# A change to a kernel

A Trainium2 kernel in Tile for eight cores. Each change is traced through the code before it is run; then its result is given, and at the end why.

## The inputs

From the reference program:

~~~python
D_MODEL = 1024
BATCH = 1
SEQ = 256
DEPTH = 1
HEAD_DIM = D_MODEL // 16
N_FOX_HEADS = 8
N_MOBA_HEADS = 8
FOX_WIDTH = N_FOX_HEADS * HEAD_DIM
MOBA_WIDTH = N_MOBA_HEADS * HEAD_DIM
IN_COLS = 3 * FOX_WIDTH + N_FOX_HEADS + 3 * MOBA_WIDTH + 2 * D_MODEL
Q_BLOCK = 128
MOBA_BLOCK = 256
MOBA_TOPK = 3
MOBA_Q_CHUNK = 32
PEER_HEADS = 8
PEER_N_KEYS = 128
PEER_N_EXPERTS = PEER_N_KEYS * PEER_N_KEYS
PEER_TOPK = 16
PEER_QUERY_DIM = 256
PEER_HALF = PEER_QUERY_DIM // 2
PEER_TOKEN_CHUNK = 128
EPS = 1e-6
NEG = -1e30
kernel_name = "hybrid_fox_moba_peer_adaln_block"
_drawn_inputs = setup_float32
def setup_float32(seed: int = 0) -> dict:
    key = jax.random.key(0)
    ks = jax.random.split(key, 20)
    D = D_MODEL
    nrm = lambda k, shape, s: jax.random.normal(k, shape, jnp.float32) * s
    return {
        "x": nrm(ks[0], (BATCH, SEQ, D), 1.0),
        "c": nrm(ks[1], (BATCH, D), 1.0),
        "w_ada": nrm(ks[2], (DEPTH, D, 6 * D), D ** -0.5),
        "b_ada": nrm(ks[3], (DEPTH, 6 * D), 0.02),
        "norm1_g": 1.0 + nrm(ks[4], (DEPTH, D), 0.05),
        "w_in": nrm(ks[5], (DEPTH, D, IN_COLS), D ** -0.5),
        "b_fgate": jnp.linspace(1.0, 4.0, N_FOX_HEADS, dtype=jnp.float32)[None, :] + nrm(ks[6], (DEPTH, N_FOX_HEADS), 0.1),
        "fox_q_g": 1.0 + nrm(ks[7], (DEPTH, HEAD_DIM), 0.05),
        "fox_k_g": 1.0 + nrm(ks[8], (DEPTH, HEAD_DIM), 0.05),
        "moba_q_g": 1.0 + nrm(ks[9], (DEPTH, HEAD_DIM), 0.05),
        "moba_k_g": 1.0 + nrm(ks[10], (DEPTH, HEAD_DIM), 0.05),
        "w_up_fox": nrm(ks[11], (DEPTH, FOX_WIDTH, D), FOX_WIDTH ** -0.5),
        "w_up_moba": nrm(ks[12], (DEPTH, MOBA_WIDTH, D), MOBA_WIDTH ** -0.5),
        "w_out": nrm(ks[13], (DEPTH, D, D), D ** -0.5),
        "norm2_g": 1.0 + nrm(ks[14], (DEPTH, D), 0.05),
        "w_peer_q": nrm(ks[15], (DEPTH, D, PEER_HEADS * PEER_QUERY_DIM), D ** -0.5),
        "peer_sub_keys": nrm(ks[16], (DEPTH, PEER_HEADS, 2, PEER_N_KEYS, PEER_HALF), PEER_HALF ** -0.5),
        "peer_u": nrm(ks[17], (DEPTH, PEER_N_EXPERTS, D), D ** -0.5),
        "peer_v": nrm(ks[18], (DEPTH, PEER_N_EXPERTS, D), (PEER_HEADS * PEER_TOPK) ** -0.5),
    }
def setup_float32(seed=0):
    import zlib
    import numpy as np
    out = dict(_drawn_inputs(seed))
    spreads = {}
    factors = {'b_ada': 3.555,
     'norm1_g': 3.81,
     'fox_q_g': 8.0,
     'fox_k_g': 8.0,
     'moba_q_g': 8.0,
     'moba_k_g': 8.0,
     'norm2_g': 7.963}
    for name, (base, spread) in spreads.items():
        noise = np.random.default_rng([zlib.crc32(name.encode()), seed]).standard_normal(out[name].shape)
        drawn = base * np.exp(spread * noise) if base else spread * noise
        out[name] = jnp.asarray(drawn.astype(out[name].dtype))
    for name, factor in factors.items():
        out[name] = (out[name] * factor).astype(out[name].dtype)
    return out
def setup_inputs():
    return {k: jnp.asarray(v).astype(jnp.bfloat16) for k, v in setup_float32(0).items()}
~~~

## The kernel

This version passes the check below.

~~~python
import concourse.bass as bass
from concourse import mybir
F32 = mybir.dt.float32
BF = mybir.dt.bfloat16
U32 = mybir.dt.uint32
AL = mybir.AluOpType
ACT = mybir.ActivationFunctionType
AX = mybir.AxisListType
GROUPS = [list(range(8))]
ALL = ("core_a", "core_b", "hbm")
def input_shard_spec():
    return {
        "c": (None, ALL),
        "w_ada": (None, ALL, None),
        "w_up_fox": (None, None, ALL),
        "w_up_moba": (None, None, ALL),
        "w_out": (None, ALL, None),
        "b_fgate": (None, ALL),
        "w_peer_q": (None, None, ALL),
        "peer_sub_keys": (None, ALL, None, None, None),
        "peer_u": (None, ALL, None),
        "peer_v": (None, ALL, None),
    }
def kernel(tc, ins, outs):
    nc = tc.nc
    P = nc.gpsimd
    def dep(later, earlier, sync=True):
        cls = mybir.DependencyClass.Sync if sync else mybir.DependencyClass.NoSync
        tc.add_manual_dep(later.ins, earlier.ins.name, mybir.DependencyInfo(cls, mybir.DependencyReason.DATA),
                          reason="order")
    class InOrder:
        def __init__(self, engine):
            self.engine, self.last = engine, None
        def __getattr__(self, name):
            f = getattr(self.engine, name)
            if name in ("partition_id", "dma_start"):
                return f
            def call(*a, **k):
                i = f(*a, **k)
                if self.last is not None:
                    dep(i, self.last, sync=False)
                self.last = i
                return i
            return call
    V, S, T = InOrder(nc.vector), InOrder(nc.scalar), InOrder(nc.tensor)
    mm = T.matmul
    def exchange(dst, src, pat, kind):
        with tc.collective(replica_groups=GROUPS, shared_outs=[dst], sems=1) as cc:
            (r,) = cc.sems
            inc = cc.remote_dma_broadcast_einops(dst, src, remote_sem=r, **{kind: pat})
            cc.wait_inc(r, inc, acquire=[dst])
    def gather(dst, src):
        exchange(dst, src, "R p f -> S p R f", "repeat")
    def alltoall(dst, src):
        exchange(dst, src, "R p S f -> S p R f", "rearrange")
    with tc.sbuf_pool(name="sb", bufs=1) as sb, tc.psum_pool(name="ps", bufs=6) as psp, \
            tc.psum_pool(name="pr", bufs=2) as psr:
        shared = {"wa2": "s2", "wt": "s2", "wa1": "s3", "gs0": "s3", "xr": "s4", "gs1": "s4",
                  "junk": "s5", "h2": "s5", "hh": "s6", "oa0": "s6", "hl": "s7", "oa1": "s7", "wg": "s8", "ob0": "s8",
                  "wi": "s9", "ob1": "s9", "ya": "s10", "y0_s": "s10", "xo_s": "s11", "y0_r": "s11"}
        def tile(name, shape, dt=F32):
            return sb.tile(shape, dt, name=name, tag=shared.get(name, name))
        def bank(name, dt=F32, pool=psp):
            n = 512 if dt == F32 else 1024
            return pool.tile([128, n], dt, name=name, tag="bank")
        last_act = [S.preload_act_table_set("natural_log_exp_and_others")]
        def act(*a, **k):
            i = S.activation(*a, **k)
            dep(i, last_act[0], sync=False)
            return i
        def switch(name, prev):
            i = S.preload_act_table_set(name)
            dep(i, prev, sync=False)
            last_act[0] = i
            return i
        win = ins["w_in"][0]
        last_load = []
        def load(out, in_, after=None):
            i = nc.sync.dma_start(out=out, in_=in_)
            if last_load:
                dep(i, last_load[-1], sync=False)
            last_load.append(i)
            if after is not None:
                dep(i, after)
            return i
        cc_ = tile("cc", [128, 1], BF)
        S.dma_start(out=cc_[:], in_=ins["c"][0].rearrange("(p o) -> p o", o=1))
        vec = tile("vec", [64, 128], BF)
        S.dma_start(out=vec[0:8, :], in_=ins["norm1_g"][0].rearrange("(k p) -> k p", p=128))
        S.dma_start(out=vec[8:16, :], in_=ins["norm2_g"][0].rearrange("(k p) -> k p", p=128))
        S.dma_start(out=vec[16:64, :], in_=ins["b_ada"][0].rearrange("(k p) -> k p", p=128))
        brow = tile("brow", [128, 1], BF)
        V.memset(brow[:], 0.0)
        xr = tile("xr", [128, 2, 1024], BF)
        load(xr[:, 0], ins["x"][0, 0:128])
        wa1 = tile("wa1", [128, 2048], BF)
        load(wa1[:], ins["w_ada"][0, :, 0:2048])
        load(xr[:, 1], ins["x"][0, 128:256])
        pid = nc.sync.partition_id()
        pidv = V.partition_id()
        wi = tile("wi", [128, 8, 385], BF)
        def load_wi(j, o, after=None):
            return load(wi[:, :, j * 64:(j + 1) * 64],
                        win[:, bass.ds(pid * 64 + o, 64)].rearrange("(k p) c -> p k c", p=128), after)
        for j, o in enumerate((0, 1544)):
            load_wi(j, o)
        ones_w = tile("ones_w", [128, 256], BF)
        V.memset(ones_w[:], 1.0)
        def warm(n):
            pw_ = bank("warm", pool=psr)
            for i in range(n):
                mm(pw_[:, 0:256], ones_w[:, 0:128], ones_w[:], start=True, stop=True)
        warm(18)
        ones_b = tile("ones_b", [128, 128], BF)
        ident = tile("ident", [128, 128], BF)
        V.memset(ones_b[:], 1.0)
        P.affine_select(out=ident[:], in_=ones_b[:], pattern=[[1, 128]], base=0, channel_multiplier=-1,
                        compare_op=AL.is_equal, fill=0.0)
        gvec = tile("gvec", [2, 128], BF)
        slopes = tile("slopes", [128, 8])
        for r in range(8):
            P.memset(slopes[:, r:r + 1], 8.0 * 2.0 ** -(r + 1))
        alib = tile("alib", [128, 256], BF)
        kpos = tile("kpos", [1, 256])
        P.iota(kpos[:], pattern=[[1, 256]], base=0, channel_multiplier=0, allow_small_or_imprecise_dtypes=True)
        P.memset(alib[:], 0.0)
        eps = tile("eps", [128, 1])
        V.memset(eps[:], 1e-6)
        bones = tile("bones", [128, 128])
        V.memset(bones[:], 0.0)
        V.memset(bones[0:64, 0:64], 1.0)
        V.memset(bones[64:128, 64:128], 1.0)
        V.tensor_scalar(alib[0:1, :], kpos[:], slopes[0:1, bass.ds(pidv, 1)], None, AL.mult)
        ones_f = tile("ones_f", [128, 128])
        P.memset(ones_f[:], 1.0)
        identf = tile("identf", [128, 128])
        P.affine_select(out=identf[:], in_=ones_f[:], pattern=[[1, 128]], base=0, channel_multiplier=-1,
                        compare_op=AL.is_equal, fill=0.0)
        tri = tile("tri", [128, 256])
        P.memset(tri[:, 128:256], 1.0)
        P.affine_select(out=tri[:, 0:128], in_=ones_f[:], pattern=[[1, 128]], base=0, channel_multiplier=-1,
                        compare_op=AL.is_ge, fill=0.0)
        negm = tile("negm", [128, 128], BF)
        zer = tile("zer", [128, 128])
        P.memset(zer[:], 0.0)
        P.affine_select(out=negm[:], in_=zer[:], pattern=[[-1, 128]], base=0, channel_multiplier=1,
                        compare_op=AL.is_ge, fill=-1e30)
        iota = tile("iota", [128, 128, 16], BF)
        iok = tile("iok", [128, 16, 16], BF)
        P.iota(iota[:], pattern=[[1, 128], [0, 16]], base=0, channel_multiplier=0, allow_small_or_imprecise_dtypes=True)
        P.iota(iok[:], pattern=[[0, 16], [1, 16]], base=0, channel_multiplier=0, allow_small_or_imprecise_dtypes=True)
        ec = tile("ec", [128, 1])
        act(ec[:], cc_[:], ACT.Exp, scale=-1.0)
        V.tensor_scalar_add(ec[:], ec[:], 1.0)
        V.reciprocal(ec[:], ec[:])
        V.tensor_tensor(ec[:], ec[:], cc_[:], AL.mult)
        sc = tile("sc", [128, 2], BF)
        V.tensor_copy(sc[:, 0:1], ec[:])
        V.tensor_tensor(sc[:, 1:2], ec[:], sc[:, 0:1], AL.subtract)
        def modulation(name, w, n):
            pm = bank(f"pm{name}")
            for j in range(n):
                i_ = mm(pm[:, 2 * j:2 * j + 2], w[:, j * 128:(j + 1) * 128], sc[:], start=(j == 0), stop=(j == n - 1))
            mp = tile(f"mp{name}", [128, n])
            i_ = V.tensor_reduce(mp[:], pm[:, 0:2 * n].rearrange("p (j two) -> p j two", two=2), AX.X, AL.add)
            mg = tile(f"mg{name}", [128, 8, n])
            gather(mg[:], mp[:])
            return mg, i_
        def total(name, mg, n):
            m = tile(f"m{name}", [128, n])
            V.tensor_reduce(m[:], mg[:].rearrange("p r j -> p j r"), AX.X, AL.add)
            return m
        junk = tile("junk", [128, 1024], BF)
        rst = tile("rst", [128, 2])
        xn = []
        dgh = [tile(f"dgh{b}", [128, 128], BF) for b in range(2)]
        dgl = [tile(f"dgl{b}", [128, 128], BF) for b in range(2)]
        def rms(b):
            o = slice(b, b + 1)
            act(junk[:], xr[:, b], ACT.Square, accum_out=rst[:, o])
            act(rst[:, o], rst[:, o], ACT.Ln, scale=1.0 / 1024, bias=eps[:])
            act(rst[:, o], rst[:, o], ACT.Exp, scale=-0.5)
        def diagonal(b):
            o = slice(b, b + 1)
            V.tensor_scalar(dgh[b][:], ident[:], rst[:, o], None, AL.mult)
            V.scalar_tensor_tensor(dgl[b][:], ident[:], rst[:, o], dgh[b][:], AL.mult, AL.subtract)
        def scaled(b):
            for g in range(2):
                px = bank(f"px{b}{g}")
                for i in range(4):
                    k = 4 * g + i
                    for n_, dg in ((0, dgh[b]), (1, dgl[b])):
                        mm(px[:, i * 128:(i + 1) * 128], xr[:, b, k * 128:(k + 1) * 128], dg[:], start=(n_ == 0), stop=(n_ == 1))
                    xn.append(px[:, i * 128:(i + 1) * 128])
        rms(0)
        diagonal(0)
        ms1, mod_mm = modulation("1", wa1, 16)
        scaled(0)
        rms(1)
        pvt = bank("pvt", BF)
        T.transpose(pvt[:, 0:64], vec[0:64, :], ident[0:64, 0:64])
        vt = tile("vt", [128, 64])
        V.tensor_copy(vt[:], pvt[:, 0:64])
        bvt = vt[:, 16:64]
        warm(10)
        gg = tile("gg", [128, 1])
        def gains():
            pgt = bank("pgt", BF, pool=psr)
            T.transpose(pgt[:, 0:2], gvec[:], ident[0:2, 0:2])
            V.tensor_copy(gt[:], pgt[:, 0:2])
            V.tensor_tensor(gg[:], gt[:, 0:1], gt[:, 1:2], AL.mult)
        gt = tile("gt", [128, 2])
        load_wi(2, 512, after=mod_mm)
        for j, o in ((3, 2056), (4, 1024), (5, 2568)):
            load_wi(j, o)
        load(wi[:, :, 384:385], win[:, bass.ds(pid + 1536, 1)].rearrange("(k p) c -> p k c", p=128))
        for row, lo, nm in ((0, 0, "fox_q_g"), (0, 64, "moba_q_g"), (1, 0, "fox_k_g"), (1, 64, "moba_k_g")):
            load(out=gvec[row:row + 1, lo:lo + 64], in_=ins[nm][:, :])
        load(out=brow[0:1, :], in_=ins["b_fgate"][:, :])
        m1 = total("1", ms1, 16)
        a1 = tile("a1", [128, 8])
        sh1 = tile("sh1", [128, 8])
        bhl = tile("bhl", [128, 8, 2], BF)
        V.tensor_tensor(a1[:], m1[:, 8:16], bvt[:, 8:16], AL.add)
        V.tensor_tensor(sh1[:], m1[:, 0:8], bvt[:, 0:8], AL.add)
        V.scalar_tensor_tensor(a1[:], a1[:], 1.0, vt[:, 0:8], AL.add, AL.mult)
        V.tensor_copy(bhl[:, :, 0], sh1[:])
        V.tensor_scalar(dgh[1][:], ident[:], rst[:, 1:2], None, AL.mult)
        V.tensor_tensor(bhl[:, :, 1], sh1[:], bhl[:, :, 0], AL.subtract)
        V.scalar_tensor_tensor(dgl[1][:], ident[:], rst[:, 1:2], dgh[1][:], AL.mult, AL.subtract)
        scaled(1)
        hh = tile("hh", [128, 2, 8, 128], BF)
        hl = tile("hl", [128, 2, 8, 128], BF)
        def split(b, ks=(0, 4, 1, 5, 2, 6, 3, 7)):
            for k in ks:
                act(hh[:, b, k, :], xn[8 * b + k], ACT.Copy, scale=a1[:, k:k + 1])
                V.scalar_tensor_tensor(hl[:, b, k, :], xn[8 * b + k], a1[:, k:k + 1], hh[:, b, k, :], AL.mult, AL.subtract)
        split(0)
        uT = tile("uT", [128, 8, 2048], BF)
        wg = tile("wg", [128, 8, 2, 128], BF)
        for j in range(2):
            load(wg[:, :, j, :], win[:, bass.ds(pid * 128 + 3080 + j * 1024, 128)].rearrange("(k p) c -> p k c", p=128))
        wup = tile("wup", [128, 8, 128], BF)
        load(wup[0:64], ins["w_up_fox"][0].rearrange("(h p) c -> p h c", p=64))
        load(wup[64:128], ins["w_up_moba"][0].rearrange("(h p) c -> p h c", p=64))
        wo = tile("wo", [128, 1024], BF)
        load(wo[:], ins["w_out"][0])
        xw = tile("xw", [32, 1024], BF)
        for b in range(2):
            load(xw[b * 16:(b + 1) * 16, :], ins["x"][0, bass.ds(pid * 16 + b * 128, 16)])
        wa2 = tile("wa2", [128, 4096], BF)
        kr = tile("kr", [128, 2, 128], BF)
        wq = tile("wq", [128, 8, 256], BF)
        vv = tile("vv", [128, 16, 1024], BF)
        def load_v(i, after=None, src="peer_v"):
            return load(vv[:, 2 * i:2 * i + 2, :],
                        ins[src][0, i * 256:(i + 1) * 256, :].rearrange("(a p) d -> p a d", p=128), after)
        load(wa2[:], ins["w_ada"][0, :, 2048:6144])
        load_v(0, None, "peer_u")
        bcol = tile("bcol", [128, 3])
        fbias = tile("fbias", [128, 1])
        def qk_bias():
            pbias = bank("pbias", pool=psr)
            for j in range(2):
                for k in range(8):
                    mm(pbias[:, 2 * j:2 * j + 2], wi[:, k, j * 128:(j + 1) * 128], bhl[:, k, :],
                       start=(j == 0 and k == 0), stop=(j == 1 and k == 7))
            V.tensor_reduce(bcol[:, 0:2], pbias[:, 0:4].rearrange("p (j two) -> p j two", two=2), AX.X, AL.add)
        def value_bias():
            pvb = bank("pvb", pool=psr)
            for k in range(8):
                mm(pvb[:, 0:2], wi[:, k, 256:384], bhl[:, k, :], start=(k == 0), stop=False)
            for c in range(2):
                for k in range(8):
                    mm(pvb[:, 16:17], bhl[:, k, c:c + 1].to_broadcast([128, 128]), wi[:, k, 384:385], start=False, stop=False)
            mm(pvb[:, 16:17], ones_b[:], brow[:], start=False, stop=True)
            V.tensor_reduce(bcol[:, 2:3], pvb[:, 0:2], AX.X, AL.add)
            V.tensor_copy(fbias[:], pvb[:, 16:17])
        qkn = tile("qkn", [128, 2, 256])
        qkb = tile("qkb", [128, 2, 256])
        sqk = tile("sqk", [128, 2, 256])
        rqk = tile("rqk", [128, 2, 256])
        vs = tile("vs", [128, 2, 128], BF)
        fz = tile("fz", [128, 2])
        fa = tile("fa", [128, 2])
        lf = tile("lf", [128, 2])
        pz, pv = {}, {}
        def project_qk(b, between=()):
            between = dict(between)
            pz[b] = bank(f"pz{b}")
            for n, k in enumerate((0, 4, 1, 5, 2, 6, 3, 7)):
                for h_ in (hh, hl):
                    for j in range(2):
                        mm(pz[b][:, j * 128:(j + 1) * 128], wi[:, k, j * 128:(j + 1) * 128], h_[:, b, k, :],
                           start=(n == 0 and h_ is hh and j == 0), stop=(n == 7 and h_ is hl and j == 1))
                if n in between:
                    between[n]()
        def project_f(b):
            pv[b] = bank(f"pv{b}")
            for h_ in (hh, hl):
                for k in range(8):
                    mm(pv[b][:, 128:129], h_[:, b, k, :], wi[:, k, 384:385], start=(h_ is hh and k == 0), stop=(h_ is hl and k == 7))
        def project_v(b):
            for k in range(8):
                mm(pv[b][:, 0:128], hh[:, b, k, :], wi[:, k, 256:384], start=(k == 0), stop=(k == 7))
        def squares(b):
            for j in range(2):
                act(sqk[:, b, j * 128:(j + 1) * 128], pz[b][:, j * 128:(j + 1) * 128], ACT.Square, bias=bcol[:, j:j + 1])
            V.tensor_scalar(qkb[:, b, 0:128], pz[b][:, 0:128], bcol[:, 0:1], gg[:, 0:1], AL.add, AL.mult)
            V.tensor_scalar(qkb[:, b, 128:256], pz[b][:, 128:256], bcol[:, 1:2], None, AL.add)
        def normalise(b):
            pn = bank(f"pn{b}", pool=psr)
            mm(pn[:, 0:256], bones[:], sqk[:, b], start=True, stop=True)
            return pn
        def rsqrt(b, pn):
            act(rqk[:, b], pn[:, 0:256], ACT.Ln, scale=1.0 / 64, bias=eps[:])
            act(rqk[:, b], rqk[:, b], ACT.Exp, scale=-0.5)
        def scale_qk(b):
            V.tensor_tensor(qkn[:, b], qkb[:, b], rqk[:, b], AL.mult)
        def forget(b):
            o = slice(b, b + 1)
            V.tensor_tensor(fz[:, o], pv[b][:, 128:129], fbias[:], AL.add)
            V.scalar_tensor_tensor(fa[:, o], fz[:, o], -1.0, fz[:, o], AL.mult, AL.min)
            act(fa[:, o], fa[:, o], ACT.Exp)
            act(fa[:, o], fa[:, o], ACT.Ln, bias=1.0)
            V.tensor_scalar(fz[:, o], fz[:, o], 0.0, None, AL.min)
            V.tensor_tensor(lf[:, o], fa[:, o], fz[:, o], AL.subtract)
            V.tensor_scalar(lf[:, o], lf[:, o], 8.0, None, AL.mult)
        pb = tile("pb", [128, 2, 384], BF)
        pe = tile("pe", [128, 2, 384])
        pt = tile("pt", [128, 2, 384], BF)
        y_own = tile("y_own", [128, 2, 128], BF)
        ya = tile("ya", [128, 2, 8, 128], BF)
        rz = tile("rz", [128, 2, 2])
        pss = {}
        def scores(q):
            n = (128, 256)[q]
            pss[q] = [bank(f"s{q}{h}", pool=psp if q else psr)[:, 0:n] for h in range(2)]
            mm(pss[q][1], ones_b[:], alib[:, 0:n], start=True, stop=False)
            mm(pss[q][0], lf[:, 0:1].to_broadcast([128, 128]), tri[:, 0:n], start=True, stop=False)
            if q:
                mm(pss[q][0][:, 128:256], lf[:, 1:2].to_broadcast([128, 128]), tri[:, 0:128], start=False, stop=False)
            for h in range(2):
                mm(pss[q][h][:, n - 128:n], ident[:], negm[:], start=False, stop=False)
            for h in range(2):
                r_ = slice(64 * h, 64 * h + 64)
                for kb in range(q + 1):
                    mm(pss[q][h][:, kb * 128:(kb + 1) * 128], qkn[r_, q, 0:128], qkn[r_, kb, 128:256],
                       start=False, stop=(kb == q))
        def softmax(q):
            c0, n = ((0, 128), (128, 256))[q]
            mx = tile(f"mx{q}", [128, 2])
            nm = tile(f"nm{q}", [128, 2])
            zs = tile(f"zs{q}", [128, 2])
            for h in range(2):
                V.tensor_reduce(mx[:, h:h + 1], pss[q][h], AX.X, AL.max)
                V.tensor_scalar(nm[:, h:h + 1], mx[:, h:h + 1], -0.125, None, AL.mult)
                i_ = act(pe[:, h, c0:c0 + n], pss[q][h], ACT.Exp, scale=0.125, bias=nm[:, h:h + 1],
                         accum_out=zs[:, h:h + 1])
            for h in range(2):
                V.reciprocal(rz[:, q, h:h + 1], zs[:, h:h + 1])
                V.tensor_scalar(pb[:, h, c0:c0 + n], pe[:, h, c0:c0 + n], rz[:, q, h:h + 1], None, AL.mult)
            return i_
        def turn(q):
            c0, n = ((0, 128), (128, 256))[q]
            ptp = bank(f"ptp{q}", BF)
            ptv = ptp[:, 0:2 * n].rearrange("p (h c) -> p h c", h=2)
            for h in range(2):
                for c in range(0, n, 128):
                    T.transpose(ptv[:, h, c:c + 128], pb[:, h, c0 + c:c0 + c + 128], ident[:])
            V.tensor_copy(pt[:, :, c0:c0 + n], ptv)
        def values(q):
            c0 = (0, 128)[q]
            py = bank(f"py{q}")
            for h in range(2):
                r_ = slice(64 * h, 64 * h + 64)
                for kb in range(q + 1):
                    mm(py[r_, 0:128], vs[:, kb, r_], pt[:, h, c0 + kb * 128:c0 + (kb + 1) * 128],
                       start=(kb == 0), stop=(kb == q))
            i_ = V.tensor_scalar(y_own[:, q], py[:, 0:128], bcol[:, 2:3], None, AL.add)
            gather(ya[:, q], y_own[:, q])
            return i_
        put = {}
        def turn_u(e):
            put[e] = bank(f"ut{e}", BF)
            for k in range(8):
                T.transpose(put[e][:, k * 128:(k + 1) * 128], vv[:, e, k * 128:(k + 1) * 128], ident[:])
        def keep_u(e, copy):
            return copy(uT[:, :, e * 128:(e + 1) * 128], put[e][:].rearrange("p (k c) -> p k c", k=8))
        def transpose_u(e, copy=None):
            turn_u(e)
            return keep_u(e, copy or S.copy)
        sg = tile("sg", [128, 2, 256])
        gb = tile("gb", [128, 2])
        def gate_bias():
            pgb = bank("pgb")
            for j in range(2):
                for k in range(8):
                    mm(pgb[:, 2 * j:2 * j + 2], wg[:, k, j, :], bhl[:, k, :], start=(j == 0 and k == 0), stop=(j == 1 and k == 7))
            V.tensor_reduce(gb[:], pgb[:, 0:4].rearrange("p (j two) -> p j two", two=2), AX.X, AL.add)
        def gates(b):
            pg = bank(f"pg{b}")
            for j in range(2):
                for k in range(8):
                    mm(pg[:, j * 128:(j + 1) * 128], wg[:, k, j, :], hh[:, b, k, :], start=(j == 0 and k == 0),
                       stop=(j == 1 and k == 7))
            return pg
        def sigmoids(b, pg):
            for j in range(2):
                V.tensor_scalar(sg[:, b, j * 128:(j + 1) * 128], pg[:, j * 128:(j + 1) * 128], gb[:, j:j + 1], -40.0,
                                AL.add, AL.max)
            act(sg[:, b], sg[:, b], ACT.Exp, scale=-1.0)
            act(sg[:, b], sg[:, b], ACT.Ln, bias=1.0)
            return act(sg[:, b], sg[:, b], ACT.Exp, scale=-1.0)
        mxa = tile("mxa", [128, 2, 256])
        mix = tile("mix", [128, 2, 128], BF)
        xo_s = tile("xo_s", [128, 2, 8, 8, 16], BF)
        xo_r = tile("xo_r", [128, 2, 8, 128], BF)
        x2 = tile("x2", [128, 2, 8, 16])
        sq2 = tile("sq2", [128, 2, 8, 16], BF)
        rs2 = tile("rs2", [128, 2, 16])
        ms2_ = tile("ms2_", [128, 16])
        nw = tile("nw", [128, 16])
        xa2 = tile("xa2", [128, 2, 8, 16])
        h2o = tile("h2o", [128, 2, 8, 16], BF)
        h2 = tile("h2", [128, 2, 8, 128], BF)
        h2v = h2[:].rearrange("p b r (k t) -> p b k r t", k=8)
        def bc(ap):
            return ap.unsqueeze(2).to_broadcast([128, 8, 16])
        def sum_over_cores(name, rec):
            pr_ = bank(name)
            for r in range(8):
                i_ = mm(pr_[:, 0:128], ident[:], rec[:, r, :], start=(r == 0), stop=(r == 7))
            return pr_[:, 0:128], i_
        mix_done = []
        pus = {}
        def mixer_up(b):
            pus[b] = [bank(f"pu{b}{j}") for j in range(2)]
            for j in range(2):
                for h in range(8):
                    i_ = mm(pus[b][j][:, 0:128], wup[64 * j:64 * j + 64, h, :], ya[64 * j:64 * j + 64, b, h, :],
                            start=(h == 0), stop=(h == 7))
            return i_
        def mixer_gate(b):
            for j in range(2):
                V.tensor_tensor(mxa[:, b, j * 128:(j + 1) * 128], sg[:, b, j * 128:(j + 1) * 128], pus[b][j][:, 0:128], AL.mult)
            mix_done.append(V.tensor_tensor(mix[:, b], mxa[:, b, 0:128], mxa[:, b, 128:256], AL.add))
        def mixer_out(b):
            for g in range(2):
                po = bank(f"xo{b}{g}")
                for i in range(4):
                    d = 4 * g + i
                    mm(po[:, i * 128:(i + 1) * 128], wo[:, d * 128:(d + 1) * 128], mix[:, b], start=True, stop=True)
                i_ = (V.tensor_copy if g else S.copy)(xo_s[:, b, :, 4 * g:4 * g + 4, :].rearrange("p s i t -> p i s t"),
                                                      po[:].rearrange("p (i s t) -> p i s t", i=4, s=8))
            alltoall(xo_r[:, b], xo_s[:, b].rearrange("p s i t -> p s (i t)"))
            return i_
        def residual(b):
            red, first = sum_over_cores(f"xor{b}", xo_r[:, b])
            V.tensor_tensor(x2[:, b], red.rearrange("p (k t) -> p k t", k=8), bc(gate1), AL.mult)
            V.tensor_tensor(x2[:, b], x2[:, b], xo[:, b], AL.add)
            act(sq2[:, b], x2[:, b], ACT.Square)
            V.tensor_tensor(xa2[:, b], x2[:, b], bc(a2[:]), AL.mult)
            return first
        def second_norm(b, between=()):
            between = list(between)
            ps2 = bank(f"ssq2{b}")
            for k in range(8):
                mm(ps2[:, 0:16], ones_b[:], sq2[:, b, k, :], start=(k == 0), stop=(k == 7))
            r_ = rs2[:, b]
            if b == 0:
                act(r_, ps2[:, 0:16], ACT.Ln, scale=1.0 / 1024, bias=eps[:])
                act(r_, r_, ACT.Exp, scale=-0.5)
            else:
                steps = [lambda: V.tensor_scalar(ms2_[:], ps2[:, 0:16], 1.0 / 1024, 1e-6, AL.mult, AL.add),
                         lambda: V.tensor_scalar(nw[:].bitcast(U32), ms2_[:].bitcast(U32), 1, None, AL.logical_shift_right),
                         lambda: V.tensor_scalar(r_.bitcast(U32), nw[:].bitcast(U32), -1.0, float(0x5F3759DF), AL.mult, AL.add)]
                steps += [lambda: V.tensor_tensor(nw[:], r_, r_, AL.mult),
                          lambda: V.scalar_tensor_tensor(nw[:], nw[:], -0.5, ms2_[:], AL.mult, AL.mult),
                          lambda: V.scalar_tensor_tensor(r_, nw[:], 1.5, r_, AL.add, AL.mult)] * 2
                for step in steps:
                    step()
                    if between:
                        between.pop(0)()
            V.tensor_tensor(xa2[:, b], xa2[:, b], r_.unsqueeze(1).to_broadcast([128, 8, 16]), AL.mult)
            if between:
                between.pop(0)()
            done = V.tensor_tensor(h2o[:, b], xa2[:, b], bc(shift2), AL.add)
            gather(h2[:, b], h2o[:, b].rearrange("p k t -> p (k t)"))
            for step in between:
                step()
            return done
        xo = tile("xo", [128, 2, 8, 16])
        kT = tile("kT", [128, 256], BF)
        def own_tokens():
            pw = bank("pw", BF)
            for k in range(8):
                T.transpose(pw[:, k * 32:(k + 1) * 32], xw[:, k * 128:(k + 1) * 128], ident[0:32, 0:32])
            V.tensor_copy(xo[:].rearrange("p b k t -> p k b t"), pw[:, 0:256].rearrange("p (k b t) -> p k b t", k=8, b=2))
        def keys():
            pk_ = bank("pkt", BF)
            for a in range(2):
                T.transpose(pk_[:, a * 128:(a + 1) * 128], kr[:, a, :], ident[:])
            S.copy(kT[:], pk_[:, 0:256])
        qT = tile("qT", [128, 2, 256], BF)
        st = tile("st", [128, 2, 2, 16])
        it = tile("it", [128, 2, 2, 16], U32)
        itb = tile("itb", [128, 2, 2, 16], BF)
        tv = tile("tv", [128, 2, 16])
        tp = tile("tp", [128, 2, 16], U32)
        pkk = tile("pkk", [128, 2, 3, 16])
        cand = tile("cand", [128, 2, 16, 16])
        gz = tile("gz", [128, 2])
        nv = tile("nv", [128, 2])
        gx = tile("gx", [128, 2, 16])
        gd = tile("gd", [128, 2, 16])
        pab = tile("pab", [128, 2, 2, 16], U32)
        pabf = tile("pabf", [128, 2, 2, 16], BF)
        oh = tile("oh", [128, 2, 2, 16, 16], BF)
        pkT = tile("pkT", [16, 2, 3, 128], BF)
        pr = tile("pr", [128, 2, 3, 16], BF)
        q_done = {}
        pq = {}
        def query(b):
            pq[b] = bank(f"pqq{b}")
            for half in range(2):
                for k in range(8):
                    mm(pq[b][:, half * 128:(half + 1) * 128], wq[:, k, half * 128:(half + 1) * 128], h2v[:, b, k],
                       start=(k == 0), stop=(k == 7))
        def query_keep(b, copy):
            return copy(qT[:, :, b * 128:(b + 1) * 128], pq[b][:, 0:256].rearrange("p (h t) -> p h t", h=2))
        def query_scores(b):
            psc = bank(f"psc{b}", pool=psr)
            for half in range(2):
                mm(psc[:, half * 128:(half + 1) * 128], qT[:, half, b * 128:(b + 1) * 128],
                   kT[:, half * 128:(half + 1) * 128], start=True, stop=True)
            return psc
        def route(b, psc):
            route_top(b, psc)
            route_rest(b)
        wcs = {}
        def top_steps(b, psc):
            o = [psc[:, half * 128:(half + 1) * 128] for half in range(2)]
            w = [tile(f"w{b}{half}", [128, 128]) for half in range(2)]
            return [
                lambda: V.max(st[:, b, 0, 0:8], o[0]),
                lambda: V.max(st[:, b, 1, 0:8], o[1]),
                lambda: V.match_replace(w[0][:], st[:, b, 0, 0:8], o[0], -3e38),
                lambda: V.match_replace(w[1][:], st[:, b, 1, 0:8], o[1], -3e38),
                lambda: V.max(st[:, b, 0, 8:16], w[0][:]),
                lambda: V.max(st[:, b, 1, 8:16], w[1][:]),
                lambda: V.max_index(it[:, b, 0, 0:8], st[:, b, 0, 0:8], o[0]),
                lambda: V.tensor_tensor(cand[:, b], st[:, b, 0, :].unsqueeze(2).to_broadcast([128, 16, 16]),
                                        st[:, b, 1, :].unsqueeze(1).to_broadcast([128, 16, 16]), AL.add),
                lambda: V.max_index(it[:, b, 0, 8:16], st[:, b, 0, 8:16], w[0][:]),
                lambda: V.max_index(it[:, b, 1, 0:8], st[:, b, 1, 0:8], o[1]),
                lambda: V.max_index(it[:, b, 1, 8:16], st[:, b, 1, 8:16], w[1][:]),
            ]
        def route_top(b, psc):
            for step in top_steps(b, psc):
                step()
        def rest_steps(b):
            cv_ = cand[:, b].rearrange("p a c -> p (a c)")
            wc = tile(f"wc{b}", [128, 256])
            return [
                lambda: V.max(tv[:, b, 0:8], cv_),
                lambda: V.tensor_copy(itb[:, b], it[:, b]),
                lambda: V.match_replace(wc[:], tv[:, b, 0:8], cv_, -3e38),
                lambda: V.tensor_scalar(nv[:, b:b + 1], tv[:, b, 0:1], -0.5, None, AL.mult),
                lambda: V.max(tv[:, b, 8:16], wc[:]),
                lambda: act(gx[:, b], tv[:, b], ACT.Tanh, scale=0.5, bias=nv[:, b:b + 1]),
                lambda: V.max_index(tp[:, b, 0:8], tv[:, b, 0:8], cv_),
                lambda: V.max_index(tp[:, b, 8:16], tv[:, b, 8:16], wc[:]),
                lambda: V.tensor_scalar(gd[:, b], gx[:, b], -1.0, 1.0, AL.mult, AL.add),
                lambda: V.tensor_scalar(pab[:, b, 0], tp[:, b], 4, None, AL.logical_shift_right),
                lambda: V.tensor_scalar(pab[:, b, 1], tp[:, b], 15, None, AL.bitwise_and),
                lambda: V.reciprocal(gd[:, b], gd[:, b]),
                lambda: V.tensor_copy(pabf[:, b], pab[:, b]),
                lambda: V.scalar_tensor_tensor(gx[:, b], gx[:, b], 1.0, gd[:, b], AL.add, AL.mult),
                lambda: V.tensor_tensor(oh[:, b].rearrange("p h k a -> p (h k) a"),
                                        pabf[:, b].rearrange("p h k -> p (h k)").unsqueeze(2).to_broadcast([128, 32, 16]),
                                        iok[:, 0:1, :].to_broadcast([128, 32, 16]), AL.is_equal),
                lambda: V.tensor_reduce(gz[:, b:b + 1], gx[:, b], AX.X, AL.add),
                lambda: V.tensor_tensor(oh[:, b], oh[:, b], itb[:, b].unsqueeze(2).to_broadcast([128, 2, 16, 16]), AL.mult),
                lambda: V.reciprocal(gz[:, b:b + 1], gz[:, b:b + 1]),
                lambda: V.tensor_reduce(pkk[:, b, 0:2, :], oh[:, b], AX.X, AL.add),
                lambda: V.tensor_scalar(pkk[:, b, 2, :], gx[:, b], gz[:, b:b + 1], None, AL.mult),
            ]
        def route_rest(b):
            for step in rest_steps(b):
                step()
        sent = {}
        def send_routes(b):
            ppk = bank(f"ppk{b}", pool=psr)
            for v_ in range(3):
                T.transpose(ppk[0:16, v_ * 128:(v_ + 1) * 128], pkk[:, b, v_, :], identf[:])
            sent[b] = S.copy(pkT[:, b].rearrange("p v t -> p (v t)"), ppk[0:16, 0:384])
            exchange(pr[:, b], pkT[:, b], "R k v (S t) -> S (R k) v t", "rearrange")
        gr = tile("gr", [128, 2, 8, 16, 16], BF)
        hots, dens = {}, {}
        def one_hots(b):
            oa = tile(f"oa{b}", [128, 128, 16], BF)
            ob = tile(f"ob{b}", [128, 128, 16], BF)
            for dst, v_ in ((ob, 1), (oa, 0)):
                V.tensor_tensor(dst[:], pr[:, b, v_, :].unsqueeze(1).to_broadcast([128, 128, 16]), iota[:], AL.is_equal)
            V.tensor_tensor(ob[:], ob[:], pr[:, b, 2, :].unsqueeze(1).to_broadcast([128, 128, 16]), AL.mult)
            hots[b] = oa, ob
        def densify(b):
            oa, ob = hots[b]
            gs = tile(f"gs{b}", [128, 128, 16], BF)
            for g in range(4):
                pgm = bank(f"pgm{b}{g}")
                pgv = pgm[:].rearrange("p (i t) -> p i t", t=4)
                for t in range(4):
                    mm(pgv[:, :, t], ob[:, :, 4 * g + t], oa[:, :, 4 * g + t], start=True, stop=True)
                dens[b] = S.copy(gs[:, :, 4 * g:4 * g + 4], pgv)
            alltoall(gr[:, b].rearrange("p r i t -> p r (i t)"), gs[:].rearrange("p (s i) t -> p s (i t)", s=8))
        ga = tile("ga", [128, 2, 16, 128], BF)
        wt = tile("wt", [128, 2, 16, 128], BF)
        pas = {}
        def half_a(b, g, half):
            if half == 0:
                pas[b, g] = bank(f"pa{b}{g}")
            pa = pas[b, g]
            for i in (2 * half, 2 * half + 1):
                e = 4 * g + i
                for k in range(8):
                    i_ = mm(pa[:, i * 128:(i + 1) * 128], uT[:, k, e * 128:(e + 1) * 128], h2v[:, b, k],
                            start=(k == 0), stop=(k == 7))
            return i_
        def gelu(b, g):
            return act(ga[:, b, 4 * g:4 * g + 4].rearrange("p e t -> p (e t)"), pas[b, g][:], ACT.Gelu_apprx_tanh)
        def experts_a(b, g):
            half_a(b, g, 0)
            half_a(b, g, 1)
            return gelu(b, g)
        def weigh(b):
            for e in range(0, 16, 4):
                V.tensor_tensor(wt[:, b, e:e + 4, :].rearrange("p e (r t) -> p e r t", r=8),
                                ga[:, b, e:e + 4].rearrange("p e (r t) -> p e r t", r=8),
                                gr[:, b, :, e:e + 4, :].rearrange("p r e t -> p e r t"), AL.mult)
        orow, pys = {}, {}
        def experts_y(b, ks, half=None, between=None):
            n = len(ks)
            if half != 1:
                pys[b, ks[0]] = bank(f"yo{b}{ks[0]}")
            py_ = pys[b, ks[0]]
            for e in {None: range(16), 0: range(8), 1: range(8, 16)}[half]:
                for i, d in enumerate(ks):
                    mm(py_[:, i * 128:(i + 1) * 128], vv[:, e, d * 128:(d + 1) * 128], wt[:, b, e, :],
                       start=(e == 0 and i == 0), stop=(e == 15 and i == n - 1))
        def keep_y(b, ks, dst, at):
            n = len(ks)
            v = pys[b, ks[0]][:, 0:n * 128].rearrange("p (i s t) -> p i s t", i=n, s=8)
            for j in range(2):
                i0, i1 = j * n // 2, (j + 1) * n // 2
                (V.tensor_copy if j else S.copy)(
                    dst[:, :, at + i0:at + i1, :].rearrange("p s i t -> p i s t"), v[:, i0:i1])
        def buffers(name, n):
            return tile(f"{name}_s", [128, 8, n, 16], BF), tile(f"{name}_r", [128, 8, n * 16], BF)
        def send_y(bufs):
            alltoall(bufs[1][:], bufs[0][:].rearrange("p s i t -> p s (i t)"))
        def sum_y(b, k0, n, rec):
            red = bank(f"yor{b}{k0}")
            for r in range(8):
                mm(red[:, 0:n * 16], ident[:], rec[:, r, :], start=(r == 0), stop=(r == 7))
            u_ = tile(f"u{b}{k0}", [128, n, 16])
            o = tile(f"o{b}{k0}", [128, n, 16], BF)
            V.tensor_tensor(u_[:], red[:, 0:n * 16].rearrange("p (k t) -> p k t", k=n),
                            gate2[:, k0:k0 + n].unsqueeze(2).to_broadcast([128, n, 16]), AL.mult)
            V.tensor_tensor(o[:], u_[:], x2[:, b, k0:k0 + n, :], AL.add)
            pt_ = bank(f"pot{b}{k0}", BF)
            for i in range(n):
                T.transpose(pt_[0:16, i * 128:(i + 1) * 128], o[:, i, :], ident[:])
            if b not in orow:
                orow[b] = tile(f"orow{b}", [16, 1024], BF)
            V.tensor_copy(orow[b][:, k0 * 128:(k0 + n) * 128], pt_[0:16, 0:n * 128])
        def emit(b, k0, n):
            oall = tile(f"oall{b}{k0}", [128, n * 128], BF)
            c = slice(k0 * 128, (k0 + n) * 128)
            exchange(oall[:], orow[b][:, c], "R t d -> S (R t) d", "repeat")
            nc.sync.dma_start(out=outs[0][0, b * 128:(b + 1) * 128, c], in_=oall[:])
        def values_copy(b):
            (V.tensor_copy if b else S.copy)(vs[:, b], pv[b][:, 0:128])
        def middle():
            gains()
            value_bias()
        project_qk(0, {0: lambda: warm(2), 1: qk_bias, 2: lambda: warm(1), 3: lambda: warm(1), 5: middle})
        split(1, (0, 4))
        project_f(0)
        squares(0)
        warm(5)
        pn0 = normalise(0)
        forget(0)
        split(1, (1,))
        rsqrt(0, pn0)
        project_v(0)
        gate_bias()
        warm(4)
        scale_qk(0)
        scores(0)
        split(1, (5,))
        pg0 = gates(0)
        warm(3)
        softmax(0)
        values_copy(0)
        turn(0)
        warm(5)
        ya0 = values(0)
        sigmoids(0, pg0)
        ms2, mp2 = modulation("2", wa2, 32)
        warm(3)
        turn_u(0)
        load_v(1, mixer_up(0), "peer_u")
        turn_u(1)
        warm(4)
        mixer_gate(0)
        split(1, (2, 6))
        keep_u(0, S.copy)
        xo_done = mixer_out(0)
        load_v(2, xo_done, "peer_u")
        load_v(3, xo_done, "peer_u")
        m2 = total("2", ms2, 32)
        V.tensor_tensor(m2[:], m2[:], bvt[:, 16:48], AL.add)
        gate1, shift2, scale2, gate2 = (m2[:, 8 * i:8 * i + 8] for i in range(4))
        a2 = tile("a2", [128, 8])
        V.scalar_tensor_tensor(a2[:], scale2, 1.0, vt[:, 8:16], AL.add, AL.mult)
        own_tokens()
        split(1, (3, 7))
        keep_u(1, S.copy)
        project_qk(1, {5: lambda: turn_u(2)})
        keep_u(2, S.copy)
        residual(0)
        project_f(1)
        h2a = second_norm(0)
        load(wq[:], ins["w_peer_q"][0].rearrange("(k p) c -> p k c", p=128), h2a)
        load(kr[:], ins["peer_sub_keys"][0, 0].rearrange("a n c -> n a c"))
        for i in (4, 5):
            load_v(i, h2a, "peer_u")
        turn_u(3)
        squares(1)
        keep_u(3, S.copy)
        pn1 = normalise(1)
        forget(1)
        rsqrt(1, pn1)
        turn_u(4)
        project_v(1)
        keep_u(4, V.tensor_copy)
        pg1 = gates(1)
        scale_qk(1)
        turn_u(5)
        keep_u(5, S.copy)
        scores(1)
        values_copy(1)
        sigmoids(1, pg1)
        keys()
        query(0)
        last_exp = softmax(1)
        load_v(6, last_exp, "peer_u")
        query_keep(0, S.copy)
        switch("gelu_apprx_tanh_and_others", last_exp)
        half_a(0, 0, 0)
        turn(1)
        turn_u(6)
        psc0 = query_scores(0)
        top = top_steps(0, psc0)
        for _ in range(4):
            top.pop(0)()
        half_a(0, 0, 1)
        ya1 = values(1)
        load_v(7, ya1, "peer_u")
        keep_u(6, S.copy)
        gelu(0, 0)
        turn_u(7)
        keep_u(7, V.tensor_copy)
        turn_u(8)
        keep_u(8, S.copy)
        for step in top:
            step()
        turn_u(9)
        half_a(0, 1, 0)
        mixer_up(1)
        keep_u(9, S.copy)
        mixer_gate(1)
        turn_u(10)
        half_a(0, 1, 1)
        keep_u(10, S.copy)
        gelu(0, 1)
        xo1 = mixer_out(1)
        load_v(0, xo1)
        load_v(1, xo1)
        turn_u(11)
        keep_u(11, V.tensor_copy)
        turn_u(12)
        keep_u(12, S.copy)
        half_a(0, 2, 0)
        turn_u(13)
        keep_u(13, S.copy)
        rest = rest_steps(0)
        for _ in range(8):
            rest.pop(0)()
        xor1 = residual(1)
        load_v(2, xor1)
        load_v(3)
        for step in rest:
            step()
        half_a(0, 2, 1)
        gelu(0, 2)
        turn_u(14)
        keep_u(14, S.copy)
        turn_u(15)
        keep_u(15, S.copy)
        h2b = second_norm(1)
        half_a(0, 3, 0)
        send_routes(0)
        q3 = half_a(0, 3, 1)
        load_v(4, q3)
        load_v(5)
        gelu(0, 3)
        one_hots(0)
        query(1)
        query_keep(1, S.copy)
        half_a(1, 0, 0)
        psc1 = query_scores(1)
        half_a(1, 0, 1)
        gelu(1, 0)
        half_a(1, 1, 0)
        half_a(1, 1, 1)
        gelu(1, 1)
        densify(0)
        load_v(6, dens[0])
        load_v(7)
        route_top(1, psc1)
        rest = rest_steps(1)
        for _ in range(9):
            rest.pop(0)()
        weigh(0)
        for step in rest:
            step()
        half_a(1, 2, 0)
        half_a(1, 2, 1)
        gelu(1, 2)
        half_a(1, 3, 0)
        half_a(1, 3, 1)
        gelu(1, 3)
        lo, hi = (0, 1, 2, 3), (4, 5, 6, 7)
        y0, y1, y2, y3 = buffers("y0", 8), buffers("y1", 4), buffers("y2", 2), buffers("y3", 2)
        experts_y(0, lo, 0)
        send_routes(1)
        experts_y(0, lo, 1)
        one_hots(1)
        keep_y(0, lo, y0[0], 0)
        experts_y(0, hi, 0)
        densify(1)
        experts_y(0, hi, 1)
        weigh(1)
        keep_y(0, hi, y0[0], 4)
        send_y(y0)
        experts_y(1, lo)
        keep_y(1, lo, y1[0], 0)
        send_y(y1)
        sum_y(0, 0, 8, y0[1])
        emit(0, 0, 8)
        experts_y(1, (4, 5))
        keep_y(1, (4, 5), y2[0], 0)
        send_y(y2)
        sum_y(1, 0, 4, y1[1])
        emit(1, 0, 4)
        experts_y(1, (6, 7))
        keep_y(1, (6, 7), y3[0], 0)
        send_y(y3)
        sum_y(1, 4, 2, y2[1])
        sum_y(1, 6, 2, y3[1])
        emit(1, 4, 4)
~~~

## The check

Each version is built for the chip and then run in the instruction-level simulator with its race detector on. The run must end, and the outputs must be finite and agree with the reference within bounds. A version can fail by a data race, a semaphore race, a deadlock, NaN or inf, wrong values, a read of memory that it has not written, or a refusal by the build. The simulator fills memory that was never written with NaN and refuses most reads of bytes that still belong to an earlier tile. Tile gives a tile its slot at its first write; tiles of one tag take their slots in the order in which the code first writes them, while other ready work may be reordered; a deadlock over slots is found when the kernel is built. The race detector takes semaphore waits and drains, with what follows from them, as order. Queue order serves between TensorE's matmuls and transposes, except in the row-tile case below; on another engine it does not order a compute instruction's write after an earlier compute instruction's read, whatever the distance. It also counts as data races, when nothing orders them, two engines on one PSUM bank and 32-partition quadrant, reads included; two matmuls from different row tiles of one tiling mode into one bank and quadrant; and two Pool instructions in which different Q7 cores both read or both write the same 16 partitions, the cores being counted from each operand's start partition. A wait on an engine's compute instruction covers its earlier compute instructions. Most reads of SBUF or PSUM bytes last written under another tensor's name are refused, padding included.

## Change 1, to the kernel above

~~~diff
--- before.py
+++ after.py
@@ -601,8 +601,8 @@
         def one_hots(b):
             oa = tile(f"oa{b}", [128, 128, 16], BF)
             ob = tile(f"ob{b}", [128, 128, 16], BF)
-            for dst, v_ in ((ob, 1), (oa, 0)):
-                V.tensor_tensor(dst[:], pr[:, b, v_, :].unsqueeze(1).to_broadcast([128, 128, 16]), iota[:], AL.is_equal)
+            V.tensor_tensor(oa[:], pr[:, b, 0, :].unsqueeze(1).to_broadcast([128, 128, 16]), iota[:], AL.is_equal)
+            V.tensor_tensor(ob[:], pr[:, b, 1, :].unsqueeze(1).to_broadcast([128, 128, 16]), iota[:], AL.is_equal)
             V.tensor_tensor(ob[:], ob[:], pr[:, b, 2, :].unsqueeze(1).to_broadcast([128, 128, 16]), AL.mult)
             hots[b] = oa, ob
         def densify(b):
@@ -613,7 +613,7 @@
                 pgv = pgm[:].rearrange("p (i t) -> p i t", t=4)
                 for t in range(4):
                     mm(pgv[:, :, t], ob[:, :, 4 * g + t], oa[:, :, 4 * g + t], start=True, stop=True)
-                dens[b] = S.copy(gs[:, :, 4 * g:4 * g + 4], pgv)
+                dens[b] = (V.tensor_copy if g == 1 else S.copy)(gs[:, :, 4 * g:4 * g + 4], pgv)
             alltoall(gr[:, b].rearrange("p r i t -> p r (i t)"), gs[:].rearrange("p (s i) t -> p s (i t)", s=8))
         ga = tile("ga", [128, 2, 16, 128], BF)
         wt = tile("wt", [128, 2, 16, 128], BF)
@@ -799,47 +799,45 @@
         rest = rest_steps(0)
         for _ in range(8):
             rest.pop(0)()
-        xor1 = residual(1)
-        load_v(2, xor1)
-        load_v(3)
-        for step in rest:
-            step()
+        load_v(2, residual(1))
         half_a(0, 2, 1)
         gelu(0, 2)
         turn_u(14)
+        h2b = second_norm(1, rest[:6])
+        load_v(3, h2b)
+        for step in rest[6:]:
+            step()
         keep_u(14, S.copy)
         turn_u(15)
         keep_u(15, S.copy)
-        h2b = second_norm(1)
         half_a(0, 3, 0)
+        half_a(0, 3, 1)
+        gelu(0, 3)
+        query(1)
         send_routes(0)
-        q3 = half_a(0, 3, 1)
-        load_v(4, q3)
+        load_v(4, sent[0])
         load_v(5)
-        gelu(0, 3)
-        one_hots(0)
-        query(1)
         query_keep(1, S.copy)
         half_a(1, 0, 0)
+        one_hots(0)
         psc1 = query_scores(1)
-        half_a(1, 0, 1)
+        load_v(6, half_a(1, 0, 1))
         gelu(1, 0)
         half_a(1, 1, 0)
+        route_top(1, psc1)
+        densify(0)
+        load_v(7, dens[0])
         half_a(1, 1, 1)
         gelu(1, 1)
-        densify(0)
-        load_v(6, dens[0])
-        load_v(7)
-        route_top(1, psc1)
         rest = rest_steps(1)
-        for _ in range(9):
+        for _ in range(8):
             rest.pop(0)()
+        half_a(1, 2, 0)
+        half_a(1, 2, 1)
+        gelu(1, 2)
         weigh(0)
         for step in rest:
             step()
-        half_a(1, 2, 0)
-        half_a(1, 2, 1)
-        gelu(1, 2)
         half_a(1, 3, 0)
         half_a(1, 3, 1)
         gelu(1, 3)
@@ -847,8 +845,8 @@
         y0, y1, y2, y3 = buffers("y0", 8), buffers("y1", 4), buffers("y2", 2), buffers("y3", 2)
         experts_y(0, lo, 0)
         send_routes(1)
+        one_hots(1)
         experts_y(0, lo, 1)
-        one_hots(1)
         keep_y(0, lo, y0[0], 0)
         experts_y(0, hi, 0)
         densify(1)
~~~

### Trace

1. The diff, in its order.
   - `one_hots`: `oa` (tags s6, s7) is now written before `ob` (tags s8, s9).
   - `densify`: group 1 goes from PSUM to `gs` on the Vector engine; groups 0, 2 and 3 stay on the Scalar engine.
   - `load_v(2, residual(1))` replaces the two loads there.
   - `second_norm(1, rest[:6])` moves to after `turn_u(14)`; `load_v(3, h2b)` and `rest[6:]` follow it.
   - `half_a(0, 3, 1)`, `gelu(0, 3)` and `query(1)` now precede `send_routes(0)`; `load_v(4, sent[0])` and `load_v(5)` follow.
   - `one_hots(0)` sits after `half_a(1, 0, 0)`; `load_v(6)` hangs on `half_a(1, 0, 1)`.
   - `route_top(1, psc1)`, `densify(0)` and `load_v(7, dens[0])` sit between the halves of group (1, 1).
   - `rest` of batch 1 is popped 8 times instead of 9; group (1, 2) precedes `weigh(0)`.
   - `one_hots(1)` precedes `experts_y(0, lo, 1)`.

2. Are the reused SBUF slots free when the reordered `oa` and `ob` are written? `oa0` follows `hh`, last read in `gates(1)`; `ob0` follows `wg`, last read there too. `oa1` follows `hl`, last read by `project_f(1)`; `ob1` follows `wi`, last read in `project_v(1)`. All these matmuls are written far above both calls and wait on nothing in them. Each tag has just two tiles, so swapping the two writes changes no order inside a tag. The multiply by `pr[:, b, 2, :]` still comes after the comparison on `ob`.

3. Does the Vector copy of group 1 break `gs` or PSUM? For g=0 the copy fills `gs[:, :, 0:4]`, for g=1 `gs[:, :, 4:8]`, for g=3 `gs[:, :, 12:16]`, all [128, 128, 4]. The regions are disjoint in bytes. Each `pgm` is its own 2 KiB bank, so Vector reads `pgm01` while TensorE writes another bank. The copy reads fp32 PSUM and writes bf16 SBUF, which the PSUM page of the Trainium skill allows for Vector. Its inputs come after the four matmuls into that bank by tracked dependency. `alltoall` reads all of `gs`, and so waits on both engines. `dens[b]` ends as the g=3 result, a Scalar copy, a valid `after` target.

4. How do the interleaved steps count? `rest_steps` holds 20 entries. Eight are popped for batch 0, through both `max_index` into `tp`. Twelve remain. `rest[:6]` is `gd`, the two `pab`, the reciprocal, `pabf`, and the update of `gx`. `rest[6:]` runs from `oh` to `pkk[..., 2]`. In `second_norm` with b=1 the list `steps` has 3+6=9 entries, and the six steps are consumed after entries 1 to 6. The two later `if between` tests find an empty list. Nothing is lost or doubled.
   The interleaved steps write `gd`, `pab`, `pabf`, `gx`; the norm writes `ms2_`, `nw`, `rs2`, `xa2`. No name is shared. `gx` was made by the Tanh among the eight popped steps. `pkk` is complete before `send_routes(0)`.
   For batch 1, 8 then 12 steps run around `weigh(0)`; the ninth, `gd`, moves past it and still precedes its reciprocal.

5. Does any moved load overwrite `peer_u` rows not yet transposed? `load_v(i)` writes `vv[:, 2i:2i+2]`. i=2 meets `turn_u(4)` and (5); i=3 meets (6) and (7); i=5 meets (10) and (11); i=7 meets (14) and (15). All those transposes are written above the respective load, so the write after read is tracked. The `peer_v` rows are first read in `experts_y(0, lo, 0)`, below all eight loads. `residual` returns `first`, `second_norm` returns `done`, `half_a` returns its last matmul, and `sent[0]` exists before `load_v(4, sent[0])`. The `after` arguments are all real, earlier instructions, so the chain of loads closes no cycle.

6. Does `uT` hold rows 14 and 15 in time? `half_a(0, 3, 1)` reads e=14, 15. `keep_u(14, S.copy)` and `keep_u(15, S.copy)` are written above it. `half_a(0, 3, 0)` needs 12 and 13, kept earlier still.

7. Can the six slots of `psp` deadlock? The TensorE order is now: `pa02`, `ut13`, `xor1`, `ut14`, `ssq21`, `ut15`, `pa03`, `pqq1`, `pa10`, `pa11`, `pgm00` to `pgm03`, `pa12`, `pa13`.
   At `ssq21`, `pa02` has both halves written and waits only for `gelu(0, 2)`, written before. `ut14` is freed by a Scalar copy whose predecessor is that gelu.
   At `densify(0)`, `pa11` stays open with one half. Under strict rotation `pgm03` takes the slot of `pqq1`, freed by `query_keep(1)`; `pa12` takes that of `pa10`, freed by `gelu(1, 0)`. `pa13` takes that of `pa11`, whose second half is issued right after the densify matmuls.
   In `densify(1)`, `yo04` is open and the others fit: `pgm12` takes the slot of `pa12` and `pgm13` that of `pa13`, both already read by their gelu.

8. Can the three in-order chains wait in a ring?
   Vector: `one_hots(0)`, `route_top(1)`, group 1 copy, the eight steps but for the Tanh, `weigh(0)`. Scalar: `pkT` copy, `query_keep(1)`, `gelu(1, 0)`, groups 0, 2, 3, `gelu(1, 1)`, Tanh, `gelu(1, 2)`. TensorE: `query(1)`, the route transposes, `pa10` half, `psc1`, `pa10` other half, `pa11` half, densify, `pa11` other half.
   `one_hots(0)` waits for the exchange of `pr[:, 0]`, which needs the `pkT` copy and the transposes, all earlier. `route_top(1)` needs `psc1`, issued before densify. Densify waits for `one_hots(0)`. Even if the copies of `gs` were ordered as S, V, S, nothing Vector needs there sits later on Scalar. `query(1)` waits for the `h2` gather, whose source is written before it and does not need `send_routes(0)`.

9. Pool `psr` and the late part. `ppk0` and `psc1` take the two slots; `psc0` was freed by `top_steps`. `ppk1` comes after `route_top(1)` and after the `pkT` copy of batch 0. With `one_hots(1)` written earlier, Vector waits there for `pr[:, 1]`, which needs transposes placed after `experts_y(0, lo, 0)` only. `keep_y(0, lo)` behind it delays `yo00`, not the route.

10. Collectives keep one order on each core: `h2` of batch 1, `pr` of 0, `gr` of 0, `pr` of 1, `gr` of 1, then `y0`. No peer can be reached in another sequence, and each exchange still has its own `wait_inc` with `acquire`.

11. Weighing. No step left a fault. The riskiest new access is the Vector copy of `pgm01` into `gs` beside Scalar copies; distinct banks, disjoint columns and the tracked read by `alltoall` close it. The other exposure, an open `pa11` across `densify(0)`, closes on the slot count of step 7. The forecast is that the version passes.

Verdict before the run: it passes the check (chance of passing: 88 in 100).

### Result

The version passed the check.

## Why change 1 passed

A near version was refused by the build:

~~~text
AssertionError: tensor_tensor on nc.gpsimd: is_equal with in0 dt.bfloat16, in1 dt.bfloat16 and out dt.bfloat16 has no Pool-engine datapath: with a floating-point out the Pool engine runs only pow, or add, subtract and mult on floating-point inputs (neuron-cc: NCC_IBIR766 "the Pool engine only supports pow/add/subtract/mult for float TensorTensor", or NCC_IXCG966 / NCC_IXCG083 when in0 is a 32- or 64-bit integer); use nc.vector.tensor_tensor
~~~

From that version to this one:

~~~diff
--- before.py
+++ after.py
@@ -602,5 +602,5 @@
             oa = tile(f"oa{b}", [128, 128, 16], BF)
             ob = tile(f"ob{b}", [128, 128, 16], BF)
-            P.tensor_tensor(oa[:], pr[:, b, 0, :].unsqueeze(1).to_broadcast([128, 128, 16]), iota[:], AL.is_equal)
+            V.tensor_tensor(oa[:], pr[:, b, 0, :].unsqueeze(1).to_broadcast([128, 128, 16]), iota[:], AL.is_equal)
             V.tensor_tensor(ob[:], pr[:, b, 1, :].unsqueeze(1).to_broadcast([128, 128, 16]), iota[:], AL.is_equal)
             V.tensor_tensor(ob[:], ob[:], pr[:, b, 2, :].unsqueeze(1).to_broadcast([128, 128, 16]), AL.mult)
~~~

The place where this could most easily have broken is the rewritten comparison for `oa` in `one_hots`. It takes two bf16 inputs, compares them with `AL.is_equal` and writes bf16, so the engine decides whether it builds. The line that keeps it right is `V.tensor_tensor(oa[:], pr[:, b, 0, :]...iota[:], AL.is_equal)`. The near version differs only in `P.tensor_tensor` on that line, and its message names that call: `is_equal` on `nc.gpsimd` with bf16 inputs and output "has no Pool-engine datapath". The rule comes from the message: in a `tensor_tensor` with a floating-point output, Pool runs only pow, or add, subtract and mult on floating-point inputs.

The rest holds by tracked dependencies. The Vector copy of group 1 reads its own bank and fills columns 4 to 7 of `gs`, beside the Scalar copies. Every `peer_v` load stands after the transposes that read the same rows of `vv`. The six steps handed to `second_norm(1, rest[:6])` share no tile with it. No wait among the Vector, Scalar and Tensor chains closes a ring.

The trace in hindsight. The forecast was right. Steps 3, 5, 7 and 8 decided it.

Step 9 is incomplete in "which needs transposes placed after `experts_y(0, lo, 0)` only": those transposes also need `pkk` of batch 1, finished by the last of the twelve steps after `weigh(0)`. All of them stand above `one_hots(1)`, so no ring arises.

Step 4 is false in "The two later `if between` tests": four such tests find the list empty, three after entries 7 to 9 and one after the multiply by `r_`, and then the closing `for` loop does. It also leaves `h2o` out of what the norm writes. Neither slip changes its conclusion, since the six steps touch none of these tiles.

Step 7 leaves out `pu10`, `pu11`, `xo10` and `xo11`, which are above its list; its slot pairs recount correctly: `pgm03` six after `pqq1`, `pa12` six after `pa10`, `pa13` six after `pa11`.

Step 2 judged the slots of `oa` and `ob` and the place of the multiply, and never asked whether the engine has the comparison, the fault of the near version. The result settles the deadlock doubts of steps 7 to 9 for build and simulator; the check includes no run on a chip.

To carry over. When a change rewrites an elementwise comparison per engine, check that the named engine has that operation for the operand and output dtypes, as well as slots and order; here Pool has no `is_equal` in a `tensor_tensor` with a floating-point output, though the kernel's `P.affine_select` takes it as `compare_op`.
